# Transformer block with latent attention, a state-space branch and an MLP

A Trainium2 kernel in raw Bass, and a series of changes to it. Each change is traced through the code, then its result is given.

The kernel streams weight units by DMA into four `raw` slots; ACT copies each unit except the `ada` ones to `whi`, DVE forms the remainder `wlo`, and PE's `product` uses three matmuls of high and low parts per pair. The GEMM results alternate between the two PSUM banks of `G`, each use being a `Job` whose `before` counts the earlier uses of its bank that must be released on `g_free`. The attention loop treats two heads per iteration: projection, scores in banks 0 to 3, softmax shared by DVE, ACT and Pool, then transposed probabilities times values, with `ada` columns computed alongside. Output projections, the state-space groups, the merge and a squared MLP follow in further loops. Every engine has its own instruction stream, and only explicit semaphore counts order the engines against each other.

## The inputs

The reference program's inputs, by name, type and shape:

~~~text
x: float32 [1, 512, 1024]
c: float32 [1, 1024]
positions: int32 [1, 512]
w_ada: float32 [1, 1024, 6144]
b_ada: float32 [1, 6144]
g_pre_mix: float32 [1, 1024]
g_post_mix: float32 [1, 1024]
w_in: float32 [1, 1024, 8800]
g_q_lat: float32 [1, 256]
g_kv_lat: float32 [1, 256]
w_uq: float32 [1, 256, 1536]
w_ukv: float32 [1, 256, 2048]
w_o_attn: float32 [1, 1024, 1024]
conv_w: float32 [1, 4, 4096]
conv_b: float32 [1, 4096]
dt_bias: float32 [1, 32]
a_log: float32 [1, 32]
d_skip: float32 [1, 32]
g_ssm_out: float32 [1, 2048]
w_o_ssm: float32 [1, 2048, 1024]
w_out: float32 [1, 1024, 1024]
g_pre_mlp: float32 [1, 1024]
g_post_mlp: float32 [1, 1024]
w_ff1: float32 [1, 1024, 4096]
w_ff2: float32 [1, 4096, 1024]
~~~

## The kernel

This version passes the check below. Parts that the changes do not touch are left out, as marked.

~~~python
from contextlib import ExitStack
import numpy as np
import concourse.bass as bass
from concourse import mybir
P = 128
D = 1024
T = 512
TB = T // P
KC = D // P
HEADS = 8
NOPE = 128
ROPE = 64
RANK = 256
THETA = 10000.0
SSM_IN = 2 * D
SH = 32
GROUPS = 8
GH = SH // GROUPS
HD = SSM_IN // SH
GF = GH * HD
XBC = SSM_IN + 2 * GROUPS * P
TAPS = 4
FF = 4 * D
EPS = 1e-6
SCALE = float(NOPE + ROPE) ** -0.5
RAW = 4
COL_Q = 0
COL_KV = RANK
COL_KR = 2 * RANK
COL_Z = COL_KR + ROPE
COL_X = COL_Z + SSM_IN
COL_B = COL_X + SSM_IN
COL_C = COL_B + GROUPS * P
COL_DT = COL_X + XBC
COL_GA = COL_DT + SH
COL_GB = COL_GA + D
VEC = {}
VEC_ROWS = 0
for _name, _n in (("b_ada", 48), ("c", 8), ("g_pre_mix", 8), ("g_post_mix", 8), ("g_q_lat", 2),
                  ("g_kv_lat", 2), ("g_pre_mlp", 8), ("g_post_mlp", 8), ("g_ssm_out", 16)):
    VEC[_name] = (VEC_ROWS, _n)
    VEC_ROWS += _n
CON_IDENT, CON_TRI, CON_STRICT, CON_ONES, CON_MASK = (P * _i for _i in range(5))
CON_FREQ = 5 * P
CON_SIGN = CON_FREQ + 1
CON_COLS = CON_SIGN + 1
F32 = mybir.dt.float32
F32R = mybir.dt.float32r
I32 = mybir.dt.int32
ALU = mybir.AluOpType
ACT = mybir.ActivationFunctionType
AX = mybir.AxisListType
R_ADA, R_LAT, R_ATT, R_OA, R_SSM, R_OS, R_OUT, R_FF = 0, 16, 23, 71, 79, 143, 159, 167
R_END = R_FF + 64
B_LAT, B_ATT, B_OA, B_SSM, B_OS, B_OUT, B_FF = 0, 7, 23, 31, 95, 111, 119
G_LAT, G_ATT, G_OA, G_SSM, G_OS, G_OUT, G_FF = 16, 23, 95, 103, 167, 183, 191
G_PER_R = G_OA - R_OA
J_LAT, J_ATT, J_OA, J_SSM, J_OS, J_OUT, J_FF = 0, 7, 63, 71, 135, 143, 151
J_HALF = 24
SET_TRIG = 16
ROPE_DMAS = 16 * 5
SMALL = 16 * 15
MAGIC = 1.5 * 2.0 ** 23
TWO_PI_1 = 6.28125
TWO_PI_2 = float((np.float32(2 * np.pi - TWO_PI_1).view(np.uint32) & np.uint32(0xFFFFE000))
                 .view(np.float32))
TWO_PI_3 = float(2 * np.pi - TWO_PI_1 - TWO_PI_2)
PI_IN = 3.1415925
RMS_X, RMS_Q, RMS_KV, RMS_G, RMS_MIX, RMS_MLP, RMS_FF = 0, 1, 2, 3, 11, 12, 13
def constants():
    j = np.arange(P)[:, None]
    l = np.arange(P)[None, :]
    con = np.zeros((P, CON_COLS), np.float32)
    con[:, CON_IDENT:CON_IDENT + P] = j == l
    con[:, CON_TRI:CON_TRI + P] = j <= l
    con[:, CON_STRICT:CON_STRICT + P] = j > l
    con[:, CON_ONES:CON_ONES + P] = 1.0
    con[:, CON_MASK:CON_MASK + P] = np.where(l > j, -1e30, 0.0)
    half = ROPE // 2
    freq = np.float32(THETA) ** (-np.arange(half, dtype=np.float32) / np.float32(half))
    con[:, CON_FREQ] = np.tile(freq.astype(np.float32), P // half)
    con[:, CON_SIGN] = np.where(np.arange(P) % ROPE < half, -1.0, 1.0)
    return con
def at(tensor, i):
    if isinstance(i, int):
        return tensor[:, i, :]
    return tensor[:, bass.ds(i, 1), :].rearrange("p a n -> p (a n)")
def cols(tensor, i, n):
    if isinstance(i, int):
        return tensor[:, i:i + n]
    return tensor[:, bass.ds(i, n)]
def wait(eng, semaphore, value):
    if not (isinstance(value, int) and value <= 0):
        eng.wait_ge(semaphore, value)
def last_peeled(eng, count, body):
    with eng.Fori(0, count - 1) as i:
        body(i, False)
    body(count - 1, True)
def build(nc, a):
    with ExitStack() as ctx:
        Program(nc, a, ctx)
def Program(nc, a, ctx):
    def sb(name, shape, dt=F32, stack=ctx):
        return stack.enter_context(nc.sbuf_tensor(name, shape, dt))
    def sem(name):
        return ctx.enter_context(nc.semaphore(name))
# ... lines 107 to 135 left out
    rowsum = sb("rowsum", [P, 2 * TB])
    rowinv = sb("rowinv", [P, 2 * TB])
    dt_bias = sb("dt_bias", [P, SH])
    a_log = sb("a_log", [P, SH])
# ... lines 140 to 187 left out
    bank = [ctx.enter_context(nc.psum_tensor(f"bank{i}", [P, T], F32)) for i in range(8)]
    G = bank[6:8]
# ... lines 190 to 282 left out
    xt_dram = nc.dram_tensor("xt_stash", (P, KC * T), F32, kind="Internal").ap()
# ... lines 284 to 286 left out
    def unit_dst(r, kc, n):
        return raw[:, r % RAW, 0:kc * n].rearrange("p (k n) -> p k n", k=kc)
    def loads_of(sp, phase, i, u):
# ... lines 290 to 293 left out
        def whole(name, row, col):
            sp.dma_start(unit_dst(r, KC, P),
                         w_k[name][:, row:row + KC, bass.ds(col, P)]).then_inc(landed, 16)
        if phase == "ada":
            whole("w_ada", 0, u * P)
        elif phase == "lat":
            if u < 4:
                whole("w_in", 0, u * P)
            elif u < 6:
# ... lines 303 to 307 left out
                for to, of in halves:
                    for d in range(2):
                        sp.dma_start(dst[:, :, d, to:to + width], src[:, :, of:of + width])\
                          .then_inc(landed if n == 0 else krope_in, 16)
                        n += 1
            else:
# ... lines 314 to 350 left out
    ATT_STEPS = (3, 5, 8, 10) + tuple(range(11, 19))
    STREAM = [("ada", 1, 16), ("lat", 1, 7), ("att", 4, 12), ("oa", 2, 4), ("ssm", 8, 8), ("os", 4, 4),
              ("out", 2, 4)] + [(("ff", part), 4, 4) for part in range(4)]
    def used_up(phase, i, u):
        if phase in ("ada", "lat"):
            return (R_ADA if phase == "ada" else R_LAT) + u + 1
        if phase == "att":
            return G_ATT + 18 * i + ATT_STEPS[u]
        first = {"oa": G_OA, "ssm": G_SSM, "os": G_OS, "out": G_OUT}
        g = G_FF + 16 * phase[1] if isinstance(phase, tuple) else first[phase]
        return g + (8 if phase == "ssm" else 4) * i + u + 1
# ... lines 362 to 390 left out
    class Unit:
        def __init__(self, r0, b0, i, r_per, b_per, ru, bu):
            assert r_per % RAW == 0 and b_per % 2 == 0
            self.slot = (r0 + ru) % RAW
            self.landed = 16 * (i * (r_per // RAW) + (r0 + ru) // RAW + 1)
            self.par = (b0 + bu) % 2
            self.b = b0 + bu + i * b_per
    def hi_of(act, unit):
        act.wait_ge(raw_in[unit.slot], unit.landed)
        act.activation(whi[:, unit.par, :], raw[:, unit.slot, :], ACT.Copy).then_inc(w_hi, 1)
    def lo_of(dve, unit):
        dve.wait_ge(w_hi, unit.b + 1)
        dve.tensor_tensor(wlo[:, unit.par, :], raw[:, unit.slot, :], whi[:, unit.par, :].bitcast(F32),
                          ALU.subtract).then_inc(w_lo, 1)
    def u_lat(bu):
        return Unit(R_LAT, B_LAT, 0, 4, 2, bu, bu)
    def u_att(i, bu):
        ru = bu if bu < 4 else 12 + bu - 4
        return Unit(R_ATT, B_ATT, i, 12, 4, ru, bu)
    def u_run(r0, b0, per, i, bu):
        return Unit(r0, b0, i, per, per, bu, bu)
    def conv_chunk(i, k):
        return (SSM_IN // P + GROUPS + i, SSM_IN // P + i, 2 * i, 2 * i + 1)[k]
    def conv_dst(k):
        return (c_t[:, :], b_t[:, :], uu[:, 0, :], uu[:, 1, :])[k]
    def product(pe, out, pairs, first=True, last=True):
        n = 3 * len(pairs)
        k = 0
        for sh, sl, mh, ml in pairs:
            for s, m in ((sh, mh), (sh, ml), (sl, mh)):
                ins = pe.matmul(out, s, m, start=first and k == 0, stop=last and k == n - 1)
                k += 1
        return ins
    def weights(par, k, n=P):
        return whi[:, par, k * P:k * P + n], wlo[:, par, k * P:k * P + n]
    def gemm(pe, job, b, par, moving, first=True, last=True):
        pe.wait_ge(w_lo, b + 1)
        if first:
            free_job(pe, job)
        pairs = [weights(par, k) + (moving[0][:, k, :], moving[1][:, k, :]) for k in range(KC)]
        product(pe, G[job_bank(job)][:, :], pairs, first, last).then_inc(gemm_done, 1)
    class Job:
        def __init__(self, j0, i, per, k):
            assert per % 2 == 0
            self.bank = (j0 + k) % 2
            self.before = i * (per // 2) + (j0 + k) // 2
    def job_bank(job):
        return job.bank
    def free_job(pe, job):
        wait(pe, g_free[job.bank], job.before)
    def g_of(job):
        return G[job.bank]
# ... lines 443 to 451 left out
    def rms_rep(pe, r, rbank):
        pe.wait_ge(diag_done, 4 * r + 4)
        pe.matmul(rbank[:, :], ones, diag[:, :], start=True, stop=True).then_inc(rep_done, 1)
    def rms_dve(dve, r, rbank, n):
        dve.wait_ge(ssq_done, r + 1)
        dve.tensor_scalar(ms[:, :], rbank[:, 0:TB], 1.0 / n, EPS, ALU.mult, ALU.add).then_inc(ms_done, 1)
        wait(dve, rep_done, r)
        dve.wait_ge(rstd_done, r + 1)
        for tb in range(TB):
            dve.tensor_scalar(diag[:, tb * P:(tb + 1) * P], ident, rstd[:, tb:tb + 1], None, ALU.mult)\
               .then_inc(diag_done, 1)
    def rms_pool(pool, r):
        pool.wait_ge(ms_done, r + 1)
        pool.tensor_tensor(rstd[:, :], ms[:, :], minus_half[:, :], ALU.pow).then_inc(rstd_done, 1)
    def square_into(act, q, par, source):
        wait(act, sq_added, q - 1)
        act.activation(sq[:, par, :], source, ACT.Square).then_inc(sq_full, 1)
    def clear_sum(pool, n):
        wait(pool, ssq_done, n)
        pool.memset(ssum, 0.0).then_inc(sq_zero, 1)
    def add_square(pool, q, par, cleared=0):
        wait(pool, sq_zero, cleared)
        wait(pool, sq_added, q)
        pool.wait_ge(sq_full, q + 1)
        pool.tensor_tensor(ssum, ssum, sq[:, par, :], ALU.add).then_inc(sq_added, 1)
    def modulate_dve(dve, m, source, rbank):
        for c in range(KC):
            n = m * KC + c
            wait(dve, nm_u, n - 1)
            dve.tensor_tensor(tt[:, c % 2, :], source[:, c, :], rbank[:, :], ALU.mult).then_inc(nm_t, 1)
            if c:
                lo_mod(dve, n - 1, c - 1)
        lo_mod(dve, m * KC + KC - 1, KC - 1)
    def lo_mod(dve, n, c):
        dve.wait_ge(nm_h, n + 1)
        dve.tensor_tensor(alo[:, c, :], uu[:, c % 2, :], ahi[:, c, :].bitcast(F32), ALU.subtract)\
           .then_inc(nm_l, 1)
# ... lines 489 to 498 left out
    def _(pe):
# ... lines 500 to 546 left out
        def att(i, last):
            jobs = [Job(J_ATT, i, 14, k) for k in range(14)]
            def project(e):
                j = jobs[5 * e:5 * e + 5]
                b = B_ATT + 4 * i + 2 * e
                pq, pk = (B_ATT + 2 * e) % 2, (B_ATT + 2 * e + 1) % 2
# ... lines 553 to 571 left out
            def scores(e):
                h = 2 * i + e
                pe.wait_ge(proj_l, h + 1)
                for k in (2, 3):
                    pe.wait_ge(g_free[jobs[5 * e + k].bank], jobs[5 * e + k].before + 1)
                for qb in range(TB):
                    n = (qb + 1) * P
                    pe.wait_ge(s_exp, 4 * h + qb + 1)
                    out = bank[qb][:, 0:n]
                    blk = slice(qb * P, n)
                    product(pe, out, [(qn_hi[:, e, blk], qn_lo[:, e, blk], kn_hi[:, e, 0:n],
                                       kn_lo[:, e, 0:n])], last=False)
                    pe.matmul(out, q_rope[:, e, blk], kr_hi[:, 0:n], start=False, stop=False)
                    pe.matmul(out, q_rope[:, e, blk], kr_lo[:, 0:n], start=False, stop=True)\
                      .then_inc(s_full, 1)
            def attend(e):
                h = 2 * i + e
                job = jobs[10 if e == 0 else 13]
                def turn(j):
                    t = 4 * h + j
                    pe.wait_ge(pt_l, t + 1)
                    for qb in range(j, TB):
                        ins = pe.transpose(bank[4 + j % 2][:, qb * P:(qb + 1) * P],
                                           probs[:, e, qb, j * P:(j + 1) * P], ident)
                    ins.then_inc(pt_full, 1)
                def values(j):
                    t = 4 * h + j
                    pe.wait_ge(pt_l, t + 3)
                    if j == 0:
                        free_job(pe, job)
                    kb = slice(j * P, (j + 1) * P)
                    product(pe, g_of(job)[:, j * P:T],
                            [(v_hi[:, e, kb], v_lo[:, e, kb], pthi[:, j % 2, j * P:T],
                              ptlo[:, j % 2, j * P:T])], first=(j == 0), last=(j == TB - 1))\
                        .then_inc(pv_done, 1)
                pe.wait_ge(p_norm, 4 * h + 4)
                turn(0)
                turn(1)
                values(0)
                turn(2)
                values(1)
                turn(3)
                values(2)
                values(3)
            def ada(k):
                job = jobs[11 + k]
                free_job(pe, job)
                for n in range(4):
                    unit = Unit(R_ATT, 0, i, 12, 4, 4 + 4 * k + n, 0)
                    pe.wait_ge(raw_in[unit.slot], unit.landed)
                    for c in range(KC):
                        ins = pe.matmul(g_of(job)[:, n:n + 1], raw[:, unit.slot, c * P:(c + 1) * P],
                                        silu_c[:, c:c + 1], start=(c == 0), stop=(c == KC - 1))
                    ins.then_inc(gemm_done, 1)
            project(0)
            scores(0)
            project(1)
# ... lines 629 to 634 left out
        final = Job(J_ATT, 3, 14, 13)
        pe.wait_ge(g_free[final.bank], final.before + 1)
        def oa(i, last):
            for k in range(4):
                gemm(pe, Job(J_OA, i, 4, k), B_OA + 4 * i + k, (B_OA + k) % 2,
                     (fhi[:, 0:KC, :], flo[:, 0:KC, :]))
# ... lines 641 to 644 left out
        def group(i, last):
            def blk(k):
                gemm(pe, Job(J_SSM, i, 8, k), B_SSM + 8 * i + k, (B_SSM + k) % 2, h_act)
            def turn_in(n, source, to, conv):
                pe.wait_ge(cv_out, 2 + 4 * i + conv + 1)
                for ch in range(TB):
                    ins = pe.transpose(to[:, ch * P:(ch + 1) * P], source[:, ch * P:(ch + 1) * P], ident)
                ins.then_inc(tin_done, 1)
# ... lines 653 to 683 left out
            def turn_y(ch):
                pe.wait_ge(y_done, 4 * i + ch + 2)
                if ch == 0:
                    pe.wait_ge(tin_copied, 3 * i + 3)
                for f in range(2):
                    ins = pe.transpose(bank[4 + f][:, ch * P:(ch + 1) * P], y[:, f * P:(f + 1) * P], ident)
                ins.then_inc(yt_done, 1)
            blk(0)
            blk(1)
            blk(2)
            pe.wait_ge(gt_done, 2 * i + 1)
# ... lines 695 to 720 left out
        def os_(i, last):
            for c in range(2):
                job = Job(J_OS, i, 2, c)
                for half in range(2):
                    k = 2 * c + half
                    gemm(pe, job, B_OS + 4 * i + k, (B_OS + k) % 2,
                         (fhi[:, KC * half:KC * (half + 1), :], flo[:, KC * half:KC * (half + 1), :]),
                         first=(half == 0), last=(half == 1))
        last_peeled(pe, 4, os_)
        pe.wait_ge(mg_l, 1 + KC)
        def out_(i, last):
            for k in range(4):
                gemm(pe, Job(J_OUT, i, 4, k), B_OUT + 4 * i + k, (B_OUT + k) % 2, h_act)
# ... lines 734 to 742 left out
            def up(i, last, b0=b0, j0=j0):
                for k in range(4):
                    gemm(pe, Job(j0, i, 4, k), b0 + 4 * i + k, (b0 + k) % 2, h_act)
            last_peeled(pe, 4, up)
            pe.wait_ge(ff_l, 1 + 16 * (half + 1))
            def down(i, last, b0=b0 + 16, j0=j0 + 16):
                for c in range(2):
                    job = Job(j0, i, 2, c)
                    for part in range(2):
                        k = 2 * c + part
                        gemm(pe, job, b0 + 4 * i + k, (b0 + k) % 2,
                             (fhi[:, KC * part:KC * (part + 1), :], flo[:, KC * part:KC * (part + 1), :]),
                             first=(part == 0), last=(part == 1))
# ... lines 756 to 766 left out
    def _(act):
# ... lines 768 to 776 left out
        for dst, name in ((dt_bias, "dt_bias"), (a_log, "a_log"), (d_half, "d_skip")):
            act.dma_start(dst[:, :], a[name].broadcast_to([P, SH])).then_inc(small_in, 16)
        act.wait_ge(vec_t, 1)
        act.activation(vec[:, :], bank[7][:, 0:VEC_ROWS], ACT.Copy).then_inc(vec_c, 1)
# ... lines 781 to 791 left out
        for k in range(2):
            hi_of(act, u_lat(k))
        act.wait_ge(setup, 4)
        modulate_act(act, 0, g_mix, 0)
        act.wait_ge(stash, 16)
        act.wait_ge(nm_l, KC)
        act.dma_start(pos_i, a["positions"].broadcast_to([P, T])).then_inc(pos_in, 16)
        for k in range(4):
            job = Job(J_LAT, 0, 2, k)
            act.wait_ge(gemm_done, G_LAT + k + 1)
            if k == 0:
                act.wait_ge(sq_added, KC)
            act.activation(sq[:, k, :] if k < 2 else tt[:, k - 2, :], g_of(job)[:, :], ACT.Square)\
               .then_inc(lat_sq, 1)
            act.activation(lat[:, k, :], g_of(job)[:, :], ACT.Copy).then_inc(g_free[job.bank], 1)
            if k == 2:
                act.wait_ge(krope_in, 16 * 4)
            hi_of(act, u_lat(k + 2))
        act.wait_ge(setup, 4 + SET_TRIG)
        act.activation(sin, sin, ACT.Sin).then_inc(trig, 1)
        act.activation(cos, cos, ACT.Sin).then_inc(trig, 1)
        act.wait_ge(gemm_done, G_LAT + 5)
        hi_of(act, u_lat(6))
        act.wait_ge(gemm_done, G_LAT + 6)
        act.wait_ge(rope_in[0], ROPE_DMAS)
        hi_of(act, u_att(0, 0))
        for k in range(4):
            if k == 2:
                act.wait_ge(gemm_done, G_LAT + 7)
                hi_of(act, u_att(0, 1))
            act.wait_ge(lat_u, k + 1)
            act.activation(lathi[:, k, :], uu[:, k % 2, :], ACT.Copy).then_inc(lat_h, 1)
        act.wait_ge(kr_v, 1)
        act.activation(kr_hi, rope1, ACT.Copy).then_inc(kr_h, 1)
        act.activation(a_log[:, :], a_log[:, :], ACT.Exp).then_inc(dt_a, 1)
        act.wait_ge(dt_v, 1)
        act.activation(dtneg, dtneg, ACT.Exp).then_inc(dt_a, 1)
        act.wait_ge(dt_a, 2)
        act.activation(dtneg, dtneg, ACT.Ln, bias=1.0).then_inc(dt_a, 1)
        act.wait_ge(dt_mm, 1)
        act.activation(decay[:, :, :].rearrange("p a n -> p (a n)"), bank[2][:, 0:3 * P], ACT.Exp)\
           .then_inc(dt_a, 1)
        def att(i, last):
            jobs = [Job(J_ATT, i, 14, k) for k in range(14)]
            def project(e):
                h, g, j = 2 * i + e, G_ATT + 18 * i + 5 * e, jobs[5 * e:5 * e + 5]
                act.wait_ge(gemm_done, g + 1)
                act.activation(qn_hi[:, e, :], g_of(j[0])[:, :], ACT.Copy).then_inc(proj_h, 1)
                if e == 0:
                    act.wait_ge(gemm_done, g + 3)
                    act.wait_ge(rope_in[1], ROPE_DMAS * (i + 1))
                    hi_of(act, u_att(i, 2))
                act.wait_ge(rot, h + 1)
                act.activation(q_rope[:, e, :], rope1, ACT.Copy).then_inc(proj_h, 1)
                act.wait_ge(gemm_done, g + 4)
                act.activation(kn_hi[:, e, :], g_of(j[3])[:, :], ACT.Copy).then_inc(proj_h, 1)
                act.wait_ge(gemm_done, g + 5)
                act.activation(v_hi[:, e, :], g_of(j[4])[:, :], ACT.Copy).then_inc(proj_h, 1)
                if e == 0:
                    hi_of(act, u_att(i, 3))
            def exps(e):
                h = 2 * i + e
                act.wait_ge(s_neg, h + 1)
                for qb in range(TB):
                    n, c = (qb + 1) * P, e * TB + qb
                    act.activation(probs[:, e, qb, 0:n], bank[qb][:, 0:n], ACT.Exp, scale=SCALE,
                                   bias=negmax[:, c:c + 1], accum_out=rowsum[:, c:c + 1])\
                       .then_inc(s_exp, 1)
            def attend(e):
                h = 2 * i + e
                for j in range(TB):
                    t = 4 * h + j
                    act.wait_ge(pt_full, t + 1)
                    act.wait_ge(pv_done, t + 1)
                    act.activation(pthi[:, j % 2, j * P:T], bank[4 + j % 2][:, j * P:T], ACT.Copy)\
                       .then_inc(pt_h, 1)
                    if e == 1 and j >= 2:
                        if j == 2 and not last:
                            act.wait_ge(rope_in[0], ROPE_DMAS * (i + 2))
                        hi_of(act, u_att(i, 2 + j))
                act.wait_ge(pv_done, 2 + 4 * h + 4)
                act.activation(at(fhi, h), g_of(jobs[10 if e == 0 else 13])[:, :], ACT.Copy)\
                   .then_inc(o_h, 1)
            project(0)
# ... lines 876 to 881 left out
        def oa(i, last):
            for k in range(4):
                job = Job(J_OA, i, 4, k)
                act.wait_ge(gemm_done, G_OA + 4 * i + k + 1)
                act.activation(at(buf1, 4 * i + k), g_of(job)[:, :], ACT.Copy, scale=0.5)\
                   .then_inc(g_free[job.bank], 1)
                hi_of(act, u_run(R_OA, B_OA, 4, i, k + 2))
        last_peeled(act, 2, oa)
        def group(i, last):
            def stream(k):
                act.wait_ge(gemm_done, G_SSM + 8 * i + k + 1)
                return Job(J_SSM, i, 8, k)
            def refill(k):
                hi_of(act, u_run(R_SSM, B_SSM, 8, i, k + 2))
            def conv(k):
                v = 4 * i + k
# ... lines 898 to 903 left out
                refill(k)
                act.wait_ge(g_free[job.bank], job.before + 1)
                if k == 2:
                    act.wait_ge(yg_l, 2 * i + 1)
                act.activation(conv_dst(k), tt[:, k % 2, :], ACT.Tanh, scale=0.5).then_inc(cv_tanh, 1)
            def copy_in(n, dst, src):
                act.wait_ge(tin_done, 3 * i + n + 1)
                act.activation(dst, src, ACT.Copy).then_inc(tin_copied, 1)
            def exp_decay(ch):
                n = 4 * i + ch
                act.wait_ge(seg_done, n + 2)
                act.wait_ge(yd_done, n + 1)
                act.activation(sq[:, ch % 2, :], bank[0][:, :], ACT.Exp).then_inc(e_done, 1)
            def z_gate(f):
                job = stream(4 + f)
                act.activation(zs[:, f, :], g_of(job)[:, :], ACT.Tanh, scale=0.5).then_inc(z_tanh, 1)
                refill(4 + f)
# ... lines 921 to 946 left out
        def os_(i, last):
            for c in range(2):
                for half in range(2):
                    k = 2 * c + half
                    act.wait_ge(gemm_done, G_OS + 4 * i + k + 1)
                    hi_of(act, u_run(R_OS, B_OS, 4, i, k + 2))
                act.wait_ge(mg_u, 2 * i + c + 1)
                act.activation(at(ahi, 2 * i + c), uu[:, c, :], ACT.Copy).then_inc(mg_h, 1)
# ... lines 955 to 957 left out
        def out_(i, last):
            for k in range(4):
                c = 4 * i + k
                job = Job(J_OUT, i, 4, k)
                act.wait_ge(gemm_done, G_OUT + c + 1)
                square_into(act, KC + c, k % 2, g_of(job)[:, :])
                act.activation(at(buf2, c), g_of(job)[:, :], ACT.Copy).then_inc(g_free[job.bank], 1)
                hi_of(act, u_run(R_OUT, B_OUT, 4, i, k + 2))
# ... lines 966 to 970 left out
        for half in range(2):
# ... lines 972 to 983 left out
            def down(i, last, r0=r0 + 16, b0=b0 + 16, g0=g0 + 16, j0=j0 + 16, half=half):
                for c in range(2):
# ... lines 986 to 994 left out
                    else:
                        act.wait_ge(g_free[job.bank], job.before + 1)
                        square_into(act, 3 * KC + 2 * i + c, c % 2, at(buf2, 2 * i + c))
            last_peeled(act, 4, down)
# ... lines 999 to 1004 left out
    def _(dve):
# ... lines 1006 to 1026 left out
        def chain(ins):
            ins.then_inc(setup, 1)
            step[0] += 1
            dve.wait_ge(setup, step[0])
        def reduced(out, quarter):
# ... lines 1032 to 1036 left out
            chain(dve.scalar_tensor_tensor(out, turns, -TWO_PI_3, out, ALU.mult, ALU.add))
            chain(dve.tensor_scalar(out, out, quarter * 2 * np.pi, PI_IN, ALU.add, ALU.min))
            chain(dve.tensor_scalar(out, out, -PI_IN, None, ALU.max))
        lo_of(dve, u_lat(2))
        dve.wait_ge(pos_in, 16)
        chain(dve.tensor_copy(rope2, pos_i))
        chain(dve.tensor_scalar(rope1, rope2, con[:, CON_FREQ:CON_FREQ + 1], None, ALU.mult))
        lo_of(dve, u_lat(3))
        reduced(sin, 0.0)
        lo_of(dve, u_lat(4))
        reduced(cos, 0.25)
        assert step[0] == 4 + SET_TRIG
        lo_of(dve, u_lat(5))
        dve.wait_ge(trig, 2)
        chain(dve.tensor_scalar(sin, sin, con[:, CON_SIGN:CON_SIGN + 1], None, ALU.mult))
# ... lines 1052 to 1054 left out
        rms_dve(dve, RMS_Q, bank[0], RANK)
        lo_of(dve, u_lat(6))
        job = Job(J_LAT, 0, 2, 5)
        dve.wait_ge(gemm_done, G_LAT + 6)
# ... lines 1059 to 1061 left out
        dve.tensor_tensor(rope1, rope1, rope2, ALU.add).then_inc(kr_v, 1)
        lo_of(dve, u_att(0, 0))
        def latents(k0, gain, rbank, r):
            dve.wait_ge(rep_done, r + 1)
# ... lines 1066 to 1078 left out
        dve.tensor_tensor(dtx.rearrange("p (a n) -> p a n", a=TB),
                          g_of(job)[:, 0:TB * SH].rearrange("p (a n) -> p a n", a=TB),
                          dt_bias[:, :].unsqueeze(1).broadcast_to([P, TB, SH]), ALU.add)\
           .then_inc(g_free[job.bank], 1)
        dve.wait_ge(g_free[job.bank], job.before + 1)
        dve.scalar_tensor_tensor(dtneg, dtx, -1.0, dtx, ALU.mult, ALU.min).then_inc(dt_v, 1)
        lo_of(dve, u_att(0, 1))
        latents(2, "g_kv_lat", bank[1], RMS_KV)
        dve.wait_ge(kr_h, 1)
# ... lines 1088 to 1091 left out
        dve.scalar_tensor_tensor(dta[:, :].rearrange("p (a n) -> p a n", a=TB),
                                 dtx.rearrange("p (a n) -> p a n", a=TB), -1.0,
                                 a_log[:, :].unsqueeze(1).broadcast_to([P, TB, SH]), ALU.mult, ALU.mult)\
           .then_inc(dt_v, 1)
        dve.tensor_scalar(dt_half[:, :], dtx, 0.5, None, ALU.mult).then_inc(dt_v, 1)
# ... lines 1097 to 1100 left out
           .then_inc(dt_v, 1)
        dve.wait_ge(dt_a, 4)
        dve.scalar_tensor_tensor(dt_end[:, :], dt_half[:, :], 0.5, decay[:, 1, :], ALU.mult, ALU.mult)\
           .then_inc(dt_v, 1)
        dve.tensor_scalar(decay[:, 0, :], decay[:, 0, :], 0.5, None, ALU.mult).then_inc(dt_v, 1)
        def att(i, last):
            jobs = [Job(J_ATT, i, 14, k) for k in range(14)]
            def project(e):
                h, g, j = 2 * i + e, G_ATT + 18 * i + 5 * e, jobs[5 * e:5 * e + 5]
                def low(dst, job, hi, n):
                    dve.wait_ge(proj_h, 4 * h + n)
                    return dve.tensor_tensor(dst, g_of(job)[:, :], hi.bitcast(F32), ALU.subtract)
                low(qn_lo[:, e, :], j[0], qn_hi[:, e, :], 1).then_inc(g_free[j[0].bank], 1)
                dve.wait_ge(gemm_done, g + 2)
                dve.tensor_tensor(rope1, g_of(j[1])[:, :], cos, ALU.mult).then_inc(g_free[j[1].bank], 1)
                dve.wait_ge(gemm_done, g + 3)
                dve.tensor_tensor(rope2, g_of(j[2])[:, :], sin, ALU.mult).then_inc(g_free[j[2].bank], 1)
                dve.wait_ge(g_free[j[1].bank], j[1].before + 1)
                dve.wait_ge(g_free[j[2].bank], j[2].before + 1)
                dve.tensor_tensor(rope1, rope1, rope2, ALU.add).then_inc(rot, 1)
                if e == 0:
                    lo_of(dve, u_att(i, 2))
                dve.wait_ge(proj_h, 4 * h + 2)
                dve.tensor_tensor(q_rope[ROPE:P, e, :], rope1[ROPE:P], q_rope[ROPE:P, e, :].bitcast(F32),
                                  ALU.subtract).then_inc(proj_l, 1)
                low(kn_lo[:, e, :], j[3], kn_hi[:, e, :], 3).then_inc(g_free[j[3].bank], 1)
                low(v_lo[:, e, :], j[4], v_hi[:, e, :], 4).then_inc(g_free[j[4].bank], 1)
                if e == 0:
                    lo_of(dve, u_att(i, 3))
            def softmax(e):
                h = 2 * i + e
                for qb in range(TB):
                    dve.wait_ge(s_full, 4 * h + qb + 1)
                    blk = bank[qb][:, qb * P:(qb + 1) * P]
                    dve.tensor_tensor(blk, blk, mask, ALU.add).then_inc(s_masked, 1)
                for qb in range(TB):
                    c = e * TB + qb
                    dve.wait_ge(s_masked, 4 * h + qb + 1)
                    dve.tensor_reduce(rowmax[:, c:c + 1], bank[qb][:, 0:(qb + 1) * P], AX.X, ALU.max)\
                       .then_inc(s_max, 1)
                dve.wait_ge(s_max, 4 * h + 4)
                dve.tensor_scalar(negmax[:, e * TB:(e + 1) * TB], rowmax[:, e * TB:(e + 1) * TB], -SCALE,
                                  None, ALU.mult).then_inc(s_neg, 1)
            def inverse(e):
                h = 2 * i + e
                dve.wait_ge(s_exp, 4 + 4 * h + 4)
                dve.reciprocal(rowinv[:, e * TB:(e + 1) * TB], rowsum[:, e * TB:(e + 1) * TB])\
                   .then_inc(s_inv, 1)
            def attend(e):
                h = 2 * i + e
                for j in range(TB):
                    dve.wait_ge(pt_h, 4 * h + j + 1)
                    dve.tensor_tensor(ptlo[:, j % 2, j * P:T], bank[4 + j % 2][:, j * P:T],
                                      pthi[:, j % 2, j * P:T].bitcast(F32), ALU.subtract).then_inc(pt_l, 1)
                    if e == 1 and j >= 2:
                        lo_of(dve, u_att(i, 2 + j))
                job = jobs[10 if e == 0 else 13]
                dve.wait_ge(o_h, h + 1)
                dve.tensor_tensor(at(flo, h), g_of(job)[:, :], at(fhi, h).bitcast(F32), ALU.subtract)\
                   .then_inc(g_free[job.bank], 1)
            def modulation(k):
                job = jobs[11 + k]
                col = 16 + 8 * i + 4 * k
                dve.wait_ge(gemm_done, G_ATT + 18 * i + 10 + 4 * (k + 1))
                dve.tensor_tensor(cols(mod, col, 4), g_of(job)[:, 0:4], cols(vec, col, 4), ALU.add)\
                   .then_inc(g_free[job.bank], 1)
# ... lines 1167 to 1177 left out
        final = Job(J_ATT, 3, 14, 12)
        dve.wait_ge(g_free[final.bank], final.before + 1)
        final = Job(J_ATT, 3, 14, 11)
        dve.wait_ge(g_free[final.bank], final.before + 1)
        row = VEC["g_pre_mlp"][0]
        dve.scalar_tensor_tensor(g_mlp[:, :], mod[:, 32:40], 1.0, vec[:, row:row + 8], ALU.add, ALU.mult)\
# ... lines 1184 to 1188 left out
        def oa(i, last):
            for k in range(4):
                lo_of(dve, u_run(R_OA, B_OA, 4, i, k + 2))
        last_peeled(dve, 2, oa)
        def group(i, last):
            def heads(table, ch):
                return cols(table, ch * SH + GH * i, GH)
            def refill(k):
                lo_of(dve, u_run(R_SSM, B_SSM, 8, i, k + 2))
            def conv(k):
                v = 4 * i + k
# ... lines 1200 to 1203 left out
                for n, tap in enumerate((2, 1, 0)):
# ... lines 1205 to 1210 left out
                    if n < 2:
                        ins.then_inc(cv_tap, 1)
                    else:
                        ins.then_inc(g_free[job.bank], 1)
                refill(k)
# ... lines 1216 to 1247 left out
            def advance(ch):
# ... lines 1249 to 1251 left out
                else:
                    st = state[:, :].rearrange("p (h d) -> p h d", h=GH)
                    dve.tensor_tensor(st, st, heads(decay[:, 2, :], ch).unsqueeze(2)
                                      .broadcast_to([P, GH, HD]), ALU.mult).then_inc(h_scaled, 1)
                    dve.wait_ge(h_scaled, 2 * i + ch)
                    dve.tensor_tensor(state[:, :], bank[3][:, 0:GF], state[:, :], ALU.add)\
                       .then_inc(h_done, 1)
            def z_gate(f):
                job = Job(J_SSM, i, 8, 4 + f)
                dve.wait_ge(z_tanh, 2 * i + f + 1)
                dve.scalar_tensor_tensor(zs[:, f, :], zs[:, f, :], 1.0, g_of(job)[:, :], ALU.add, ALU.mult)\
                   .then_inc(g_free[job.bank], 1)
                refill(4 + f)
# ... lines 1265 to 1273 left out
            job = Job(J_SSM, i, 8, 6)
            dve.wait_ge(g_free[job.bank], job.before + 1)
            dve.scalar_tensor_tensor(at(buf1, i), uu[:, 0, :], 1.0, at(buf1, i), ALU.add, ALU.mult)\
               .then_inc(ga_out, 1)
# ... lines 1278 to 1302 left out
        def os_(i, last):
            for c in range(2):
                n = 2 * i + c
                job = Job(J_OS, i, 2, c)
                for half in range(2):
                    lo_of(dve, u_run(R_OS, B_OS, 4, i, 2 * c + half + 2))
                dve.wait_ge(gemm_done, G_OS + 4 * i + 2 * c + 2)
                dve.wait_ge(mg_l, n + 1)
                dve.scalar_tensor_tensor(tt[:, c, :], at(buf2, n), 1.0, g_of(job)[:, :], ALU.add,
                                         ALU.mult).then_inc(g_free[job.bank], 1)
                dve.wait_ge(g_free[job.bank], job.before + 1)
                dve.scalar_tensor_tensor(uu[:, c, :], tt[:, c, :], 0.5, at(buf1, n), ALU.mult, ALU.add)\
                   .then_inc(mg_u, 1)
# ... lines 1316 to 1319 left out
        def out_(i, last):
            for k in range(4):
                lo_of(dve, u_run(R_OUT, B_OUT, 4, i, k + 2))
        last_peeled(dve, 2, out_)
        rms_dve(dve, RMS_MIX, bank[0], D)
# ... lines 1325 to 1336 left out
        for half in range(2):
            r0, b0, g0, j0 = R_FF + 32 * half, B_FF + 32 * half, G_FF + 32 * half, J_FF + J_HALF * half
            def up(i, last, r0=r0, b0=b0, half=half):
                for k in range(4):
                    f = 16 * half + 4 * i + k
                    lo_of(dve, u_run(r0, b0, 4, i, k + 2))
                    dve.wait_ge(ff_h, f + 1)
                    dve.tensor_tensor(at(flo, 4 * i + k), uu[:, k % 2, :], at(fhi, 4 * i + k).bitcast(F32),
                                      ALU.subtract).then_inc(ff_l, 1)
            last_peeled(dve, 4, up)
            def down(i, last, r0=r0 + 16, b0=b0 + 16, g0=g0 + 16, j0=j0 + 16, half=half):
                for c in range(2):
                    job = Job(j0, i, 2, c)
                    for part in range(2):
                        if not (half == 1 and last and c == 1):
                            lo_of(dve, u_run(r0, b0, 4, i, 2 * c + part + 2))
                    if half == 1:
                        dve.wait_ge(gemm_done, g0 + 4 * i + 2 * c + 2)
                        dve.tensor_tensor(at(buf2, 2 * i + c), g_of(job)[:, :], at(buf2, 2 * i + c),
                                          ALU.add).then_inc(g_free[job.bank], 1)
            last_peeled(dve, 4, down)
        rms_dve(dve, RMS_FF, bank[0], D)
        dve.wait_ge(rep_done, RMS_FF + 1)
        for c in range(KC):
            dve.scalar_tensor_tensor(tt[:, c % 2, :], buf2[:, c, :], gp_mlp[:, c:c + 1], bank[0][:, :],
                                     ALU.mult, ALU.mult).then_inc(fin_t, 1)
            dve.wait_ge(fin_t, c + 1)
            dve.tensor_tensor(buf2[:, c, :], tt[:, c % 2, :], buf1[:, c, :], ALU.add).then_inc(fin_done, 1)
            dve.wait_ge(fin_done, c + 1)
    @block.gpsimd
    def _(pool):
        pool.sem_inc(ff_q, 1)
        pool.memset(minus_half[:, :], -0.5).then_inc(pool_setup, 1)
        pool.wait_ge(pool_setup, 1)
        clear_sum(pool, 0)
        for c in range(KC):
            add_square(pool, c, c % 2, 1)
        for r in (RMS_X, RMS_Q, RMS_KV):
            rms_pool(pool, r)
        def att(i, last):
            for e in range(2):
                h = 2 * i + e
                pool.wait_ge(s_inv, h + 1)
                for qb in range(TB):
                    blk = probs[:, e, qb, 0:(qb + 1) * P]
                    inv = rowinv[:, e * TB + qb:e * TB + qb + 1]
                    if qb == 0:
                        ins = pool.tensor_tensor(blk, blk, inv.broadcast_to([P, P]), ALU.mult)
                    else:
                        ins = pool.tensor_scalar(blk, blk, inv, 1.0, ALU.mult, ALU.mult)
                    ins.then_inc(p_norm, 1)
        last_peeled(pool, HEADS // 2, att)
        pool.wait_ge(gemm_done, G_SSM)
        pool.wait_ge(dt_v, 8)
        def group(i, last):
            def ramps(ch):
                pool.wait_ge(seg_done, 4 * i + ch + 1)
                for dst, table in ((rm_hi, dta_hi), (rm_lo, dta_lo)):
                    col = cols(table, ch * SH + GH * i, GH)
                    if table is dta_hi:
                        col = col.bitcast(F32)
                    ins = pool.tensor_tensor(dst[:, :].rearrange("p (h l) -> p h l", h=GH),
                                             tri.unsqueeze(1).broadcast_to([P, GH, P]),
                                             col.unsqueeze(2).broadcast_to([P, GH, P]), ALU.mult)
                ins.then_inc(rm_done, 1)
            def scaled(ch):
                if ch == 0:
                    pool.wait_ge(tin_copied, 3 * i + 3)
                else:
                    pool.wait_ge(s_done, 3 * i + ch)
                    pool.wait_ge(y_done, 4 * i + ch + 1)
                src = x_tok[:, ch, :].rearrange("p (h d) -> p h d", h=GH)
                for dst, table in ((xdt, cols(dt_half, ch * SH + GH * i, GH)),
                                   (xend, cols(dt_end, ch * SH + GH * i, GH)),
                                   (xd, cols(d_half, GH * i, GH))):
                    ins = pool.tensor_tensor(dst[:, :].rearrange("p (h d) -> p h d", h=GH), src,
                                             table.unsqueeze(2).broadcast_to([P, GH, HD]), ALU.mult)
                ins.then_inc(xd_done, 1)
            ramps(0)
# ... lines 1416 to 1425 left out
        def out_(i, last):
            for k in range(4):
                add_square(pool, KC + 4 * i + k, k % 2, 2)
# ... lines 1429 to 1434 left out
        for half in range(2):
            def up(i, last, half=half):
                for k in range(4):
                    f = 16 * half + 4 * i + k
                    job = Job(J_FF + J_HALF * half, i, 4, k)
                    pool.wait_ge(g_free[job.bank], job.before + 1)
                    pool.wait_ge(ff_l, f + 1)
                    pool.tensor_tensor(uu[:, k % 2, :], tt[:, k % 2, :], tt[:, k % 2, :], ALU.mult)\
                        .then_inc(ff_q, 1)
            last_peeled(pool, 4, up)
        clear_sum(pool, RMS_MLP + 1)
        def down(i, last):
            for c in range(2):
                add_square(pool, 3 * KC + 2 * i + c, c, 4)
        last_peeled(pool, 4, down)
        rms_pool(pool, RMS_FF)
NAMES = ("x", "c", "positions", "w_ada", "b_ada", "g_pre_mix", "g_post_mix", "w_in", "g_q_lat",
         "g_kv_lat", "w_uq", "w_ukv", "w_o_attn", "conv_w", "conv_b", "dt_bias", "a_log", "d_skip",
         "g_ssm_out", "w_o_ssm", "w_out", "g_pre_mlp", "g_post_mlp", "w_ff1", "w_ff2")
def kernel(**inputs):
    import concourse.bacc as bacc
    from concourse.bass_utils import run_bass_kernel_spmd
    nc = bacc.Bacc("TRN2", target_bir_lowering=False, num_devices=1)
    arrays = {f"in_{n}": np.ascontiguousarray(inputs[n]) for n in NAMES}
    arrays["in_con"] = constants()
    aps = {}
    for n, v in arrays.items():
        aps[n[3:]] = nc.dram_tensor(n, v.shape, mybir.dt.from_np(v.dtype), kind="ExternalInput").ap()
    aps["out"] = nc.dram_tensor("out", (1, T, D), F32, kind="ExternalOutput").ap()
# ... lines 1464 to 1467 left out
~~~

## The check

Each version is built for the chip and then run in the instruction-level simulator with its race detector on. The run must end, and the outputs must be finite and agree with the reference within bounds. A version can fail by a data race (a PSUM bank conflict among them), a semaphore race, a deadlock, NaN or inf, wrong values, a read of memory that it has not written, or a refusal by the build. The simulator fills memory that was never written with NaN and refuses most reads of bytes that still belong to an earlier tile.

## Change 1, to the kernel above

~~~diff
--- before.py
+++ after.py
@@ -598,6 +598,7 @@
                     t = 4 * h + j
                     pe.wait_ge(pt_l, t + 3)
                     if j == 0:
+                        pe.wait_ge(proj_l, 4 * h + 4)
                         free_job(pe, job)
                     kb = slice(j * P, (j + 1) * P)
                     product(pe, g_of(job)[:, j * P:T],
@@ -1125,8 +1126,7 @@
                                   ALU.subtract).then_inc(proj_l, 1)
                 low(kn_lo[:, e, :], j[3], kn_hi[:, e, :], 3).then_inc(g_free[j[3].bank], 1)
                 low(v_lo[:, e, :], j[4], v_hi[:, e, :], 4).then_inc(g_free[j[4].bank], 1)
-                if e == 0:
-                    lo_of(dve, u_att(i, 3))
+                lo_of(dve, u_att(i, 2 * e + 3))
             def softmax(e):
                 h = 2 * i + e
                 for qb in range(TB):
~~~

The change adds a PE wait on `proj_l` before each head's first `values` product and makes DVE's `project` call `lo_of` on `u_att(i, 2 * e + 3)` for both heads. Two things are to be checked: whether the increments of `proj_l` made by that point reach `4 * h + 4`, and whether every unit meets `lo_of` exactly once, after an `hi_of` that does not depend on it.

Per head DVE increments `proj_l` once, on the `q_rope[ROPE:P, e, :]` subtraction, and `scores` waits for `h + 1`. For `h = 0` the new wait asks for 4, while heads 0 and 1 of iteration 0 give 2, so nothing in iteration 0 can meet it. PE does not get that far: in front stands `pe.wait_ge(pt_l, t + 3)`, fed by DVE's `attend(0)`. PE runs `project(1)` before any `attend`, and job 9 there reuses the bank of job 7, which only DVE's `project(1)` frees.

In that `project(1)` DVE now calls `lo_of` on `u_att(0, 5)`, whose `b` is 12, and waits for `w_hi` at 13. ACT's conversions up to `u_att(0, 3)` make 11. Units 4 and 5 come in ACT's `attend(1)`, behind `pt_full`. PE's turns there wait for `p_norm`, Pool for `s_inv`, DVE's `inverse(1)` for ACT's `exps(1)`, and `exps(1)` for `s_neg`.

`softmax(1)` supplies `s_neg` but needs `scores(1)`, hence `project(1)`, so it is queued behind the blocked `lo_of`. DVE waits for ACT and ACT for DVE.

Verdict: it deadlocks.

Result: the version deadlocked.

~~~text
DeadlockException: Deadlock detected!
simulate(): machine quiescent with 20 timeline(s) still parked — deadlock:
  core 0 I-1452: parked on SemWait { wait: SyncWait { sync_type: semaphore, id: 159, ant_name: Some("p_norm"), wait_mode: sem_ge_reg, wait_value: None, wait_reg: Some("PE_tmp_1341") }, receive_overhead_ns: 12 }
  core 0 I-4491: parked on DeviceAcquire { device: Engine { engine: Activation, component: WAIT_STAGE }, role: OTHER, parts: DeviceParts { mask: 65535, mode: 0 } }
  core 0 I-4491: parked on SemWait { wait: SyncWait { sync_type: semaphore, id: 156, ant_name: Some("s_neg"), wait_mode: sem_ge_reg, wait_value: None, wait_reg: Some("Activation_tmp_4478") }, receive_overhead_ns: 8 }
[cut]
~~~

## Change 2, to the kernel above

~~~diff
--- before.py
+++ after.py
@@ -598,6 +598,8 @@
                     t = 4 * h + j
                     pe.wait_ge(pt_l, t + 3)
                     if j == 0:
+                        v_job = jobs[5 * e + 4]
+                        pe.wait_ge(g_free[v_job.bank], v_job.before + 1)
                         free_job(pe, job)
                     kb = slice(j * P, (j + 1) * P)
                     product(pe, g_of(job)[:, j * P:T],
@@ -1379,12 +1381,8 @@
                 pool.wait_ge(s_inv, h + 1)
                 for qb in range(TB):
                     blk = probs[:, e, qb, 0:(qb + 1) * P]
-                    inv = rowinv[:, e * TB + qb:e * TB + qb + 1]
-                    if qb == 0:
-                        ins = pool.tensor_tensor(blk, blk, inv.broadcast_to([P, P]), ALU.mult)
-                    else:
-                        ins = pool.tensor_scalar(blk, blk, inv, 1.0, ALU.mult, ALU.mult)
-                    ins.then_inc(p_norm, 1)
+                    pool.tensor_scalar(blk, blk, rowinv[:, e * TB + qb:e * TB + qb + 1], 1.0, ALU.mult,
+                                       ALU.mult).then_inc(p_norm, 1)
         last_peeled(pool, HEADS // 2, att)
         pool.wait_ge(gemm_done, G_SSM)
         pool.wait_ge(dt_v, 8)
~~~

The change makes PE wait on `g_free` of the head's v job before its first `values` product, and scales all four `probs` blocks on Pool with `tensor_scalar`. Two things are to be checked: whether `g_free[v_job.bank]` at `v_job.before + 1` implies that `v_lo` is written, and whether `tensor_scalar` gives the `qb == 0` block the same scaling and `p_norm` count.

`low(v_lo[:, e, :], j[4], v_hi[:, e, :], 4)` carries the `g_free` increment of the v job, and the Trainium skill's PSUM page states that an update attached to an engine instruction fires on its completion. In iteration 0 `jobs[4]` has bank 1 and `before` 5, so head 0 waits for 6; `jobs[9]` has bank 0 and `before` 8, so head 1 waits for 9. Uses of a bank are released in job order, so `before + 1` includes the v job's own release and `v_lo` is written. The next line already asks more of the same bank: `free_job` waits for 8 for `jobs[10]` and for 10 for `jobs[13]`. Each iteration adds 7 to all of these, and no new dependency arises.

For `qb == 0` the block is `probs[:, e, 0, 0:P]` and the scalar is column `e * TB` of `rowinv`, one value per partition. Multiplying by it and then by 1.0 gives the product that the broadcast `tensor_tensor` gave. Each of the four blocks still adds 1 to `p_norm`, which matches PE's `4 * h + 4`.

Verdict: it passes the check.

Result: the version passed the check.

## Change 3, to the kernel above

~~~diff
--- before.py
+++ after.py
@@ -598,6 +598,7 @@
                     t = 4 * h + j
                     pe.wait_ge(pt_l, t + 3)
                     if j == 0:
+                        pe.wait_ge(proj_l, 4 * h + 4)
                         free_job(pe, job)
                     kb = slice(j * P, (j + 1) * P)
                     product(pe, g_of(job)[:, j * P:T],
~~~

The change adds one PE wait, on `proj_l` at `4 * h + 4`, before the `free_job` of each head's first `values` product. Two things are to be checked: whether DVE increments `proj_l` often enough per head for that value to be reached, and whether the awaited increment comes no earlier than the write of `v_lo`.

`proj_l` has one increment in DVE's `project`, on the `q_rope[ROPE:P, e, :]` subtraction, so each head adds 1, and `scores` accordingly waits for `h + 1`. In iteration 0 heads 0 and 1 bring it to 2. With `h = 0` the new wait asks for 4, which takes the projections of heads 2 and 3 in iteration 1.

That increment also stands before the `low` calls for `kn_lo` and `v_lo`, so a head's own step of `proj_l` says nothing about its `v_lo`. The count is what stops the run.

PE's `attend(0)` issues `turn(0)` and `turn(1)`, which make `pt_full` 2, and then `values(0)` stops at the new wait with `turn(2)` behind it. ACT's `attend(0)` at `j = 2` waits for `pt_full` at 3. DVE's `attend(0)` at `j = 2` waits for `pt_h` at 3, which only that ACT copy adds, so DVE never reaches the `project` of iteration 1. PE waits for DVE, DVE for ACT, and ACT for PE.

Verdict: it deadlocks.

Result: the version deadlocked.

~~~text
DeadlockException: Deadlock detected!
simulate(): machine quiescent with 13 timeline(s) still parked — deadlock:
  Core 0: ACT waits for PE, PE waits for DVE, DVE waits for ACT.
  The program has branches, so an instruction said to be still to come may never run.
  Core 0: ACT is stuck at I-4510 (EventSemaphore, just before kernel.py:867): pt_full (Sem160) is 2 and must be >= 3. PE I-1456 (Matmult, kernel.py:594) adds 1 on each pass of its loop, and PE is stuck in that loop at I-1463; 15 more instructions would add to it.
  Core 0: PE is stuck at I-1463 (EventSemaphore, just before kernel.py:421): proj_l (Sem151) is 2 and must be >= 4. DVE I-5767 (TensorTensor, kernel.py:1125) adds 1 on each pass of its loop, and DVE is stuck in that loop at I-5864; 3 more instructions would add to it.
  Core 0: DVE is stuck at I-5864 (Te
~~~
